# A change to a kernel

A Trainium2 kernel in raw Bass. Each change is traced through the code before it is run; then its result is given, and at the end why.

## The inputs

From the reference program:

~~~python
D_MODEL = 1024
BATCH = 1
SEQ = 1024
DEPTH = 2
GRID_W = 64
CTX_LEN = 256
Q_BLOCK = 128
ROPE_THETA = 10000.0
EPS = 1e-6
N_EVEN = (DEPTH + 1) // 2
N_ODD = DEPTH // 2
A_HEADS = 8
A_Q_LORA = 256
A_KV_LORA = 128
A_NOPE = 64
A_ROPE = 32
A_QK = A_NOPE + A_ROPE
A_V = 64
A_WIDTH = A_HEADS * A_V
B_HEADS = 4
B_D = 64
B_V = 2 * B_D
B_WIDTH = B_HEADS * B_V
E_SIZES = (A_Q_LORA, A_KV_LORA, A_ROPE, A_WIDTH,
           2 * B_HEADS * B_D, 2 * B_HEADS * B_D, B_WIDTH, B_WIDTH)
E_IN = sum(E_SIZES)
E_MIX = A_WIDTH + B_WIDTH
C_HEADS = 8
C_KV_HEADS = 2
C_HD = 128
C_WIDTH = C_HEADS * C_HD
O_SIZES = (C_WIDTH, C_KV_HEADS * C_HD, C_KV_HEADS * C_HD, C_WIDTH)
O_IN = sum(O_SIZES)
kernel_name = 'hybrid_mla_diff_gqa_prefix_trunk'
_drawn_inputs = setup_inputs
def setup_inputs(seed: int = 0) -> dict:
    key = jax.random.key(seed)
    ks = iter(jax.random.split(key, 40))
    def nrm(shape, scale):
        return jax.random.normal(next(ks), shape, jnp.float32) * scale
    def gain(shape):
        return 1.0 + nrm(shape, 0.05)
    D = D_MODEL
    NE, NO = N_EVEN, N_ODD
    inputs = {}
    inputs['x'] = nrm((BATCH, SEQ, D), 1.0)
    inputs['c'] = nrm((BATCH, D), 1.0)
    inputs['ctx'] = nrm((BATCH, CTX_LEN, D), 1.0)
    inputs['c_ctx'] = nrm((D,), 1.0)
    inputs['e_norm_g'] = gain((NE, D))
    inputs['e_w_mod'] = nrm((NE, D, 3 * D), 0.5 * D ** -0.5)
    inputs['e_b_mod'] = nrm((NE, 3 * D), 0.02)
    inputs['e_w_in'] = nrm((NE, D, E_IN), D ** -0.5)
    inputs['a_g_cq'] = gain((NE, A_Q_LORA))
    inputs['a_w_uq'] = nrm((NE, A_Q_LORA, A_HEADS * A_QK), A_Q_LORA ** -0.5)
    inputs['a_g_ckv'] = gain((NE, A_KV_LORA))
    inputs['a_w_ukv'] = nrm((NE, A_KV_LORA, A_HEADS * (A_NOPE + A_V)), A_KV_LORA ** -0.5)
    inputs['a_g_qn'] = gain((NE, A_QK))
    inputs['a_g_kn'] = gain((NE, A_QK))
    inputs['b_g_qn'] = gain((NE, B_D))
    inputs['b_g_kn'] = gain((NE, B_D))
    inputs['b_lam_q1'] = nrm((NE, B_D), 0.1)
    inputs['b_lam_k1'] = nrm((NE, B_D), 0.1)
    inputs['b_lam_q2'] = nrm((NE, B_D), 0.1)
    inputs['b_lam_k2'] = nrm((NE, B_D), 0.1)
    inputs['b_g_out'] = gain((NE, B_V))
    inputs['e_w_out'] = nrm((NE, E_MIX, D), E_MIX ** -0.5)
    inputs['o_norm_g'] = gain((NO, D))
    inputs['o_w_mod'] = nrm((NO, D, 3 * D), 0.5 * D ** -0.5)
    inputs['o_b_mod'] = nrm((NO, 3 * D), 0.02)
    inputs['o_w_in'] = nrm((NO, D, O_IN), D ** -0.5)
    inputs['c_g_qn'] = gain((NO, C_HD))
    inputs['c_g_kn'] = gain((NO, C_HD))
    inputs['o_w_out'] = nrm((NO, C_WIDTH, D), C_WIDTH ** -0.5)
    return inputs
def setup_inputs(seed=0):
    import zlib
    import numpy as np
    out = dict(_drawn_inputs(seed))
    spreads = {}
    factors = {'ctx': 4.675,
     'e_norm_g': 8.0,
     'e_b_mod': 4.424,
     'a_g_cq': 8.0,
     'a_w_uq': 5.027,
     'a_g_ckv': 8.0,
     'a_g_qn': 8.0,
     'a_g_kn': 8.0,
     'b_g_qn': 8.0,
     'b_g_kn': 8.0,
     'b_lam_q1': 8.0,
     'b_lam_q2': 8.0,
     'b_lam_k2': 8.0,
     'b_g_out': 8.0,
     'o_norm_g': 8.0,
     'o_b_mod': 8.0,
     'c_g_qn': 8.0,
     'c_g_kn': 8.0}
    for name, (base, spread) in spreads.items():
        noise = np.random.default_rng([zlib.crc32(name.encode()), seed]).standard_normal(out[name].shape)
        drawn = base * np.exp(spread * noise) if base else spread * noise
        out[name] = __import__('jax').numpy.asarray(drawn.astype(out[name].dtype))
    for name, factor in factors.items():
        out[name] = (out[name] * factor).astype(out[name].dtype)
    return out
~~~

## The kernel

This version passes the check below. Parts that the changes do not touch are left out, as marked.

~~~python
from contextlib import ExitStack
import numpy as np
import concourse.bass as bass
from concourse import mybir
F32 = mybir.dt.float32
F32R = mybir.dt.float32r
ALU = mybir.AluOpType
ACT = mybir.ActivationFunctionType
AX = mybir.AxisListType.X
P = 128
D = 1024
KD = D // P
# ... lines 13 to 47 left out
def setup(nc, A, K, sem, PS):
    with ExitStack() as ctx:
# ... lines 50 to 56 left out
        kinds = {"A": (A_ROPE, A_QK), "B": (B_D, B_D), "C": (C_HD, C_HD)}
# ... lines 58 to 67 left out
        def _(sp):
# ... lines 69 to 72 left out
            for n, (q, k) in {"A": ("a_g_qn", "a_g_kn"), "B": ("b_g_qn", "b_g_kn"),
                              "C": ("c_g_qn", "c_g_kn")}.items():
# ... lines 75 to 129 left out
def plan_project(layer):
    jobs = []
    def mod(l, js):
        for j in js:
            jobs.append(("mod", l, j))
            if j < 4:
                jobs.append(("modT", l, j))
# ... lines 137 to 142 left out
    first = "c0" if layer == 0 else "kv"
    for t in range(NT):
        jobs.append(("row", first, t))
        if t + 2 < NT:
            norm(t + 2)
        if t:
            jobs.append(("rowT", first, t - 1))
    jobs.append(("rowT", first, NT - 1))
    if layer == 0:
        mod(0, (4, 5))
        chunks = ("bq", "bk")
        tiles = range(NT)
    else:
        chunks = ("q0", "q1")
        tiles = range(NCT, NT)
    prev = None
    for c in chunks:
        for t in tiles:
            jobs.append(("row", c, t))
            if prev:
                jobs.append(("rowT",) + prev)
            prev = (c, t)
    jobs.append(("rowT",) + prev)
    if layer == 0:
        for t in range(NT):
            jobs.append(("v", "bv", t))
# ... lines 169 to 175 left out
    for t in range(NT):
        jobs += [("row", "uq", t, 0), ("row", "uq", t, 1)]
        if prev is not None:
# ... lines 179 to 192 left out
def project(nc, A, K, sem, PS, layer):
# ... lines 194 to 215 left out
    for j in jobs:
        if j[0] == "row" and (j[1], j[2]) not in items:
            items.append((j[1], j[2]))
# ... lines 219 to 230 left out
    pieces, piece_of = [], {}
    for c in chunk_order:
# ... lines 233 to 238 left out
        for k, s in enumerate(srcs):
            piece_of[c, k] = len(pieces)
            pieces.append(s)
# ... lines 242 to 247 left out
    if layer == 0:
        m = mod_raws(mods[:4])
        w = chunk_raws("c0")
        for i, x in enumerate(m):
            raws.append(x)
            if i % 4 == 1:
                raws.append(w[i // 4])
# ... lines 255 to 270 left out
    for i, j in enumerate(jobs):
        if j[0] in ("row", "v", "gate"):
            pos.setdefault(j[1], []).append(j)
    seq = ["c0", "bq", "bk", "bv", "ga"] if layer == 0 else ["kv", "q0", "q1", "ga"]
    nxt = {"c0": ["bq"], "bq": ["bk"], "bk": ["bv"], "bv": ["ga"], "ga": ["u", "gb"]} if layer == 0 else \
        {"kv": ["q0"], "q0": ["q1"], "q1": ["ga"], "ga": ["gb"]}
    for c in seq:
        want = [p for n in nxt[c] for p in range(piece_of[n, 0], piece_of[n, 0] + (6 if n == "u" else KD))]
        at = pos[c]
        for k, p in enumerate(want):
            if layer == 0 and c == "ga" and k >= 8:
                split_at.setdefault(at[-1], []).append(p)
            else:
                split_at.setdefault(at[min(k, len(at) - 1)], []).append(p)
    chunk_of = {p: c for (c, _), p in piece_of.items()}
    with ExitStack() as ctx:
# ... lines 287 to 293 left out
        X = sb("x_rows", [P, 2, 768])
# ... lines 295 to 319 left out
        S = {}
        def s(name):
            if name not in S:
                S[name] = sem(L + name)
            return S[name]
# ... lines 325 to 430 left out
        def row_norm(dve, ch, c, t, r):
# ... lines 432 to 459 left out
            if prev is not None:
# ... lines 461 to 474 left out
        def _(sp):
            for i, r in enumerate(raws):
                if i >= RAW:
# ... lines 478 to 480 left out
                    elif o[2] < KD - 1:
# ... lines 482 to 484 left out
                if r[0] == "w":
                    src, n = pieces[r[1]]
# ... lines 487 to 492 left out
        def _(pool):
            def split(p):
# ... lines 495 to 498 left out
                n = pieces[p][1]
# ... lines 500 to 549 left out
        def _(act):
# ... lines 551 to 567 left out
            for j in jobs:
# ... lines 569 to 572 left out
                elif j[0] == "hT":
# ... lines 574 to 582 left out
                elif j[0] == "row":
# ... lines 584 to 596 left out
                    elif c == "uk":
# ... lines 598 to 623 left out
                elif j[0] in ("v", "rowT") and j in e_no:
# ... lines 625 to 629 left out
                elif j[0] == "gate":
# ... lines 631 to 635 left out
                if layer == 0:
                    t = c_split_at.get(j)
                    if t is not None:
# ... lines 639 to 643 left out
                    if t is not None:
                        load_c(act, t)
        @block.vector
        def _(dve):
            ch = Chain(nc, dve, s("chain"))
            x_stats(dve, ch, 0)
            for j in jobs:
# ... lines 651 to 668 left out
                elif j[0] == "modT":
# ... lines 670 to 673 left out
                elif j[0] == "hT":
# ... lines 675 to 695 left out
                elif j[0] == "row":
# ... lines 697 to 712 left out
                elif j[0] == "rowT" and j[1] == "c0":
# ... lines 714 to 720 left out
                elif j[0] in ("v", "rowT"):
# ... lines 722 to 726 left out
                if layer == 0:
                    t = c_split_at.get(j)
                    if t is not None:
# ... lines 730 to 733 left out
        def _(pe):
            def landed(c, k):
                pe.wait_ge(s("w_split"), piece_of[c, k] + 1)
            for j in jobs:
# ... lines 738 to 750 left out
                elif kind == "modT":
# ... lines 752 to 756 left out
                elif kind == "hT":
                    _, t, half = j
                    pe.wait_ge(s("xn"), t + 1)
                    for k in range(4):
                        last = nc.tensor.transpose(bank[:, k * P:(k + 1) * P],
                                                   xt[:, t % 2, (4 * half + k) * P:(4 * half + k + 1) * P], K["idn"][:])
                    last.then_inc(s("job"), 1)
                elif kind == "rowT":
                    c, t = j[1], j[2]
                    r = item_no[c, t]
                    pe.wait_ge(s("y_ready"), r + 1)
                    part = j[3] if len(j) > 3 else 0
                    nb, w = (3, P) if c == "c0" else (4, A_QK) if c in ("uq", "uk") else (2, P) if c == "kv" else (4, P)
                    src = X if c == "c0" else Y
                    for k in range(nb):
                        o = (4 * part + k) * w
                        last = nc.tensor.transpose(bank[0:w, k * P:(k + 1) * P], src[:, r % 2, o:o + w], K["idn"][:])
                    last.then_inc(s("job"), 1)
                elif kind in ("row", "v") and j[1] not in ("uq", "uk"):
                    c, t = j[1], j[2]
                    pe.wait_ge(s("h_low"), 2 * t + 2)
                    n = cols[c][1]
                    tok = slice(t * P, (t + 1) * P)
                    for k in range(KD):
                        if j == pos[c][0]:
                            landed(c, k)
                        w = piece_of[c, k] % WR
                        last = three_passes(nc, bank[:, 0:n], (hh[:, k, tok], hl[:, k, tok]),
                                            (wh[:, w, 0:n], wl[:, w, 0:n]), k == 0, k == KD - 1)
                    last.then_inc(s("job"), 1)
                elif kind == "gate":
                    _, c, jj, a, n = j
                    for k in range(KD):
                        if j == pos[c][0]:
                            landed(c, k)
                        w = piece_of[c, k] % WR
                        cs = slice(jj * P, (jj + 1) * P)
                        last = three_passes(nc, bank[:, 0:n], (wh[:, w, cs], wl[:, w, cs]),
                                            (hh[:, k, a:a + n], hl[:, k, a:a + n]), k == 0, k == KD - 1)
                    last.then_inc(s("job"), 1)
                else:
                    c, t, part = j[1:]
                    if c == "uq" and part == 0:
                        pe.wait_ge(s("c_split"), t + 1)
                    if t == 0:
                        landed("u", 5)
                    ks = (0, 1) if c == "uq" else (2,)
                    n = 384 if c == "uq" else 512
                    for k in ks:
                        w = piece_of["u", 2 * k + part] % WR
                        last = three_passes(nc, bank[:, 0:n], (chh[:, k * P:(k + 1) * P], cll[:, k * P:(k + 1) * P]),
                                            (wh[:, w, 0:n], wl[:, w, 0:n]), k == ks[0], k == ks[-1])
                    last.then_inc(s("job"), 1)
class Unit:
    def __init__(self, it, s, R, kv=None):
        self.it, self.s, self.R, self.kv = it, s, R, kv
    def value(self, a, c=0, per=1):
        return self.it * (a * self.R // per) + (a * (self.s // per) + c)
    def next(self, kv=None):
        return Unit(self.it, self.s + 1, self.R, kv)
    def wait(self, eng, sem, a, c=0, per=1):
        v = self.value(a, c, per)
        if not isinstance(v, int) or v > 0:
            eng.wait_ge(sem, v)
class Plan:
    def __init__(self, kind, layer, ctx_queries):
        self.kind, self.ctx = kind, ctx_queries
        self.maps = 2 if kind == "B" else 1
        self.rows = A_QK if kind == "A" else P
        self.queries = CTX if ctx_queries else 512
        self.keys = CTX if ctx_queries else TOK
        self.QT, self.KT = self.queries // P, self.keys // P
        self.SEG = self.keys // 256
        heads = {"A": A_HEADS, "B": B_HEADS, "C": C_HEADS}[kind]
        self.per_head = 1 if ctx_queries else 2
        self.units = heads * self.per_head
        self.R = 2 if kind == "C" else 4
        self.QS = 4 if ctx_queries else 2
        self.KS = 4 if ctx_queries else 2
        self.ring = 4 if ctx_queries else 5
        if ctx_queries:
# ... lines 838 to 874 stand in the diff
        R, n = self.R, self.units // self.R
        if self.kind == "C":
            segs = [(0, 1, False), (1, 3, True), (3, 4, False), (4, 7, True), (7, 8, False)]
        elif n > 2:
            segs = [(0, 1, False), (1, n - 1, True), (n - 1, n, False)]
        else:
            segs = [(0, n, False)]
        def kv(it0, s):
            return (it0 * R + s) // (R * n // 2) if self.kind == "C" else (s // self.per_head) % self.KS
        for a, b, loop in segs:
            if loop:
                with eng.Fori(a, b) as it:
                    for s in range(R):
                        u = Unit(it, s, R, kv(a, s))
                        yield u, u.next(kv(a, s + 1) if self.kind != "C" else kv(a, s))
            else:
                for it in range(a, b):
                    for s in range(R):
                        u = Unit(it, s, R, kv(it, s))
                        yield u, None if it == n - 1 and s == R - 1 else u.next(kv(it, s + 1))
def attention(nc, A, K, sem, PS, kind, layer, ctx_queries):
    pl = Plan(kind, layer, ctx_queries)
    L = f"{kind}{int(ctx_queries)}_"
    QN, QT, KT, C, NC, maps, ring = pl.queries, pl.QT, pl.KT, pl.C, pl.NC, pl.maps, pl.ring
    rows = pl.rows
    packed = kind == "A"
    n_kv = {"A": A_HEADS, "B": B_HEADS, "C": C_KV}[kind]
    nch = len(pl.chunks)
    with ExitStack() as ctx:
        def sb(name, shape, dt=F32):
            return ctx.enter_context(nc.sbuf_tensor(L + name, shape, dt))
        S = {}
        def s(name):
            if name not in S:
                S[name] = sem(L + name)
            return S[name]
        qh = sb("q_hi", [rows, pl.QS, maps, QN], F32R)
        ql = sb("q_lo", [rows, pl.QS, maps, QN], F32R)
        kh = sb("k_hi", [rows, pl.KS, maps, pl.keys], F32R)
        kl = None if kind == "B" else sb("k_lo", [rows, pl.KS, maps, pl.keys], F32R)
        vh = sb("v_hi", [P, pl.KS, KT, P], F32R)
        vl = None if packed else sb("v_lo", [P, pl.KS, KT, P], F32R)
        prob = sb("prob", [P, 2, maps, QT, pl.keys])
        th = sb("probT_hi", [P, ring, QN], F32R)
        tl = sb("probT_lo", [P, ring, QN], F32R)
        nm = sb("neg_max", [P, 2, maps, QT, NC])
        rs = sb("row_sum", [P, 2, maps, QT, NC])
        fc = sb("factor", [P, 2, maps, QT, NC])
        gn = sb("neg_max_all", [P, maps * QT])
        den = sb("denominator", [P, maps * QT])
        low = sb("out_low", [A_V, QN]) if packed else None
        od = sb("out_rows", [P, 2, QN])
        sc = [PS[:, 2 * b:2 * b + 2, :].rearrange("p a n -> p (a n)") for b in range(2)]
        tbank = [PS[:, 4 + b, :] for b in range(2)]
        obank = [PS[:, 6 + b, :] for b in range(2)]
        vrows = A_V if packed else P
        tok0 = 0 if ctx_queries else CTX
        base_q = 0 if kind == "C" else tok0
        n_qdma = 4 * maps if kind == "B" else 2
        n_kdma = 4 if kind == "B" else 2
        n_vdma = 2
        out_row0 = A_WIDTH if kind == "B" else 0
        out_col0 = 0 if kind == "C" else tok0
        block = ctx.enter_context(nc.Block())
        def q_head(u):
            return u.value(1, 0, pl.per_head)
        def load_q(sp, u):
            sl = u.s % pl.QS
            h = q_head(u)
            c0 = base_q + (0 if ctx_queries else 512 * (u.s % 2))
            cs = slice(c0, c0 + QN)
            q_in = s(f"q_in{sl}")
            for half, dst in (("h", qh), ("l", ql)):
                if kind == "A":
                    sp.dma_start(dst[:, sl, 0, :].bitcast(F32), A["qkA" + half][bass.ds(h, 1), :, cs].rearrange("a p n -> (a p) n"))\
                        .then_inc(q_in, 16)
                elif kind == "C":
                    sp.dma_start(dst[:, sl, 0, :].bitcast(F32), A["qC" + half][bass.ds(h, 1), :, cs].rearrange("a p n -> (a p) n"))\
                        .then_inc(q_in, 16)
                else:
                    for m in range(2):
                        for up in range(2):
                            src = A["qkB" + half][0, bass.ds(h, 1), m * B_D:(m + 1) * B_D, cs]
                            sp.dma_start(dst[up * B_D:(up + 1) * B_D, sl, m, :].bitcast(F32), src.rearrange("a p n -> (a p) n"))\
                                .then_inc(q_in, 16)
        def load_kv(sp, h, sl):
            kv_in = s(f"kv_in{sl}")
            ks = slice(0, pl.keys)
            if kind == "A":
                for half, dst in (("h", kh), ("l", kl)):
                    sp.dma_start(dst[:, sl, 0, :].bitcast(F32), A["qkA" + half][bass.ds(h + A_HEADS, 1), :, ks].rearrange("a p n -> (a p) n"))\
                        .then_inc(kv_in, 16)
                for i, half in enumerate("hl"):
                    sp.dma_start(vh[:, sl, :, i * A_V:(i + 1) * A_V].bitcast(F32),
                                 A["vA" + half].rearrange("(k p) (h n) -> p k h n", p=P, h=A_HEADS)[:, 0:KT, bass.ds(h, 1), :]
                                 .rearrange("p k a n -> p k (a n)")).then_inc(kv_in, 16)
            else:
                if kind == "C":
                    for half, dst in (("h", kh), ("l", kl)):
                        sp.dma_start(dst[:, sl, 0, :].bitcast(F32), A["kC" + half][h, :, ks]).then_inc(kv_in, 16)
                else:
                    for m in range(2):
                        for up, half in enumerate("hl"):
                            src = A["qkB" + half][1, bass.ds(h, 1), m * B_D:(m + 1) * B_D, ks]
                            sp.dma_start(kh[up * B_D:(up + 1) * B_D, sl, m, :].bitcast(F32), src.rearrange("a p n -> (a p) n"))\
                                .then_inc(kv_in, 16)
                nh = C_KV if kind == "C" else B_HEADS
                for half, dst in (("h", vh), ("l", vl)):
                    sp.dma_start(dst[:, sl, :, :].bitcast(F32),
                                 A["v" + kind + half].rearrange("(k p) (h n) -> p k h n", p=P, h=nh)[:, 0:KT, bass.ds(h, 1), :]
                                 .rearrange("p k a n -> p k (a n)")).then_inc(kv_in, 16)
        kv_dmas = 16 * (n_kdma + n_vdma)
        def wait_q(eng, u):
            eng.wait_ge(s(f"q_in{u.s % pl.QS}"), u.value(16 * n_qdma, 16 * n_qdma, pl.QS))
        def wait_kv(eng, u):
            if kind == "C":
                eng.wait_ge(s(f"kv_in{u.kv}"), kv_dmas)
            else:
                eng.wait_ge(s(f"kv_in{u.kv}"), u.value(kv_dmas, kv_dmas, pl.per_head * pl.KS))
        @block.sync
        def _(sp):
            for n in range(min(pl.KS, n_kv)):
                if n == 0:
                    load_q(sp, Unit(0, 0, pl.R))
                load_kv(sp, n, n)
            for n in range(1, pl.QS):
                load_q(sp, Unit(0, n, pl.R))
            def store(u):
                u.wait(sp, s("o_out"), 1, 1)
                h = q_head(u)
                c0 = out_col0 + (0 if ctx_queries else 512 * (u.s % 2))
                dst = A[f"oT{layer}"].rearrange("(h n) t -> h n t", n=vrows)[bass.ds(h + out_row0 // vrows, 1), :, c0:c0 + QN]
                sp.dma_start(dst.rearrange("a n t -> (a n) t"), od[0:vrows, u.s % 2, :]).then_inc(s(f"o_st{u.s % 2}"), 16)
            def loads(u):
                v = Unit(u.it, u.s + pl.QS, pl.R)
                known = isinstance(u.it, int)
                if not known or u.it * pl.R + u.s + pl.QS < pl.units:
                    u.wait(sp, s("scored"), C, C)
                    load_q(sp, v)
                if kind != "C" and u.s % pl.per_head == 0:
                    h1 = u.value(1, pl.KS - 1, pl.per_head)
                    first = known and u.it == 0 and u.s == 0
                    if not first and (not known or h1 < n_kv):
                        u.wait(sp, s("multiplied"), KT, 0)
                        load_kv(sp, h1, (u.s // pl.per_head + pl.KS - 1) % pl.KS)
            for u, nxt in pl.walk(sp):
                loads(u)
                store(u)
            for b in range(2):
                sp.wait_ge(s(f"o_st{b}"), 16 * (pl.units // 2))
        def probs_of(u, m, q, k0, n):
            return prob[:, u.s % 2, m, q, k0:k0 + n]
        def chunk_views(buf, pieces):
            n = pieces[0][2]
            return [(q, k0, n, buf[:, i * n:(i + 1) * n]) for i, (q, k0, n) in enumerate(pieces)]
        def both(eng, step):
            first = Unit(0, 0, pl.R, 0)
# ... lines 1032 to 1038 stand in the diff
                    step(u, nxt, part)
# ... lines 1040 to 1046 stand in the diff
                    if i == 0:
                        wait_q(pe, nxt)
                        wait_kv(pe, nxt)
                    nxt.wait(pe, s("exped"), C, i - 1)
                    buf = sc[(nxt.s * C + i) % 2]
                    sl = nxt.s % pl.QS
                    for q, k0, n, view in chunk_views(buf, pieces):
                        qs = slice(q * P, (q + 1) * P)
                        for o in range(0, n, 512):
                            w = min(512, n - o)
                            ks = slice(k0 + o, k0 + o + w)
                            out = view[:, o:o + w]
                            if kind == "B":
                                nc.tensor.matmul(out, ql[:, sl, m, qs], kh[:, nxt.kv, m, ks], start=True, stop=False)
                                last = nc.tensor.matmul(out, qh[:, sl, m, qs], kh[:, nxt.kv, m, ks], start=False, stop=True)
                            else:
                                last = three_passes(nc, out, (qh[:, sl, 0, qs], ql[:, sl, 0, qs]),
                                                    (kh[:, nxt.kv, 0, ks], kl[:, nxt.kv, 0, ks]), True, True)
                    last.then_inc(s("scored"), 1)
                elif what == "T":
                    seg = i // 2
                    if seg < pl.dve_segs:
                        u.wait(pe, s("norm_dve"), pl.dve_segs, seg + 1)
                    else:
                        u.wait(pe, s("norm_pool"), pl.SEG - pl.dve_segs, seg - pl.dve_segs + 1)
                    u.wait(pe, s("split"), KT, i - 1)
                    bank = tbank[i % 2]
                    for q in range(QT):
                        last = nc.tensor.transpose(bank[:, q * P:(q + 1) * P], probs_of(u, 0, q, i * P, P), K["idn"][:])
                    last.then_inc(s("turned"), 1)
                elif what == "PV":
                    u.wait(pe, s("split"), KT, i + 1)
                    if i == 0:
                        u.wait(pe, s("o_out"), 1, -1)
                    r = (u.s * KT + i) % ring
                    out = obank[u.s % 2][:, 0:QN]
                    if packed:
                        def full():
                            return nc.tensor.matmul(out, vh[:, u.kv, i, :], th[:, r, :], start=i == 0, stop=i == KT - 1)
                        def top():
                            return nc.tensor.matmul(out[0:A_V], vh[:, u.kv, i, 0:A_V], tl[:, r, :], start=False, stop=False)
                        if i == 0:
                            full()
                            last = top()
                        else:
                            top()
                            last = full()
                    else:
                        last = three_passes(nc, out, (vh[:, u.kv, i, :], vl[:, u.kv, i, :]), (th[:, r, :], tl[:, r, :]),
                                            i == 0, i == KT - 1)
                    last.then_inc(s("multiplied"), 1)
            both(pe, step)
# ... lines 1099 to 1105 stand in the diff
                    if i == 0:
# ... lines 1107 to 1122 stand in the diff
                    nc.scalar.activation(f, f, ACT.Exp).then_inc(s("diff_exp"), 1)
                elif what == "OUT":
                    b = u.s % 2
                    u.wait(act, s("multiplied"), KT, KT)
                    if packed:
                        u.wait(act, s("o_out"), 1, 0)
                        nc.scalar.activation(low[:], obank[b][A_V:P, 0:QN], ACT.Copy).then_inc(s("o_low"), 1)
                    else:
                        u.wait(act, s(f"o_st{b}"), 16, 0, 2)
                        nc.scalar.activation(od[:, b, :], obank[b][:, 0:QN], ACT.Copy).then_inc(s("o_out"), 1)
            both(act, step)
# ... lines 1134 to 1140 stand in the diff
                    c = min(i // 4, NC - 1)
                    if maps == 1 and i < pl.dve_segs:
                        return
                    if i == (0 if maps == 2 else pl.dve_segs):
                        u.wait(pool, s("factors"), 1, 1)
                        pool.sem_inc(s("pool_went_on"), 1)
                    for q in range(QT):
                        for m in range(maps if i >= pl.fused_segs else 1):
                            v = probs_of(u, m, q, 256 * i, 256)
                            last = nc.gpsimd.tensor_scalar(v, v, fc[:, u.s % 2, m, q, c:c + 1], 1.0, ALU.mult, ALU.mult)
                    last.then_inc(s("norm_pool"), 1)
            both(pool, step)
        @block.vector
# ... lines 1154 to 1160 stand in the diff
                    nxt.wait(dve, s("scored"), C, i + 1)
                    n = pieces[0][2]
                    view = sc[(nxt.s * C + i) % 2][:, 0:n * len(pieces)].rearrange("p (q n) -> p q n", n=n)
                    q0 = pieces[0][0]
                    nc.vector.tensor_reduce(nm[:, nxt.s % 2, m, q0:q0 + len(pieces), c], view, AX, ALU.max,
                                            negate=True).then_inc(s("maxed"), 1)
                elif what == "T":
                    u.wait(dve, s("high"), KT, i + 1)
                    r = (u.s * KT + i) % ring
                    nc.vector.tensor_tensor(tl[:, r, :], tbank[i % 2][:, 0:QN], th[:, r, :].bitcast(F32),
                                            ALU.subtract).then_inc(s("split"), 1)
                elif what in ("N", "N0"):
                    if what == "N0":
                        u = nxt
                    c = min(i // 4, NC - 1)
                    if i >= pl.dve_segs:
                        return
                    if i == 0:
                        u.wait(dve, s("factors"), 1, 1)
                    if maps == 2:
                        u.wait(dve, s("norm_pool"), pl.SEG, i + 1)
                    if maps == 2 and i >= pl.fused_segs:
                        v0, v1 = (prob[:, u.s % 2, m, :, 256 * i:256 * i + 256] for m in range(2))
                        nc.vector.tensor_tensor(v0, v0, v1, ALU.add).then_inc(s("norm_dve"), 1)
                        return
                    for q in range(QT):
                        v = probs_of(u, 0, q, 256 * i, 256)
                        if maps == 2:
                            last = nc.vector.scalar_tensor_tensor(v, probs_of(u, 1, q, 256 * i, 256),
                                                                  fc[:, u.s % 2, 1, q, c:c + 1], v, ALU.mult, ALU.add)
                        else:
                            last = nc.vector.tensor_scalar(v, v, fc[:, u.s % 2, 0, q, c:c + 1], None, ALU.mult)
# ... lines 1193 to 1210 stand in the diff
                        link(nc.vector.reciprocal(den[:], den[:]))
                        last = nc.vector.tensor_tensor(flat[2], flat[2], den[:].unsqueeze(2).to_broadcast([P, mq, NC]),
                                                       ALU.mult)
                    else:
                        last = nc.vector.reciprocal(flat[2], flat[1])
                    if maps == 2:
                        link(last)
                        f1 = fc[:, b, 1].rearrange("p q c -> p (q c)")
                        last = nc.vector.tensor_scalar(f1, f1, K["neglam"][:], None, ALU.mult)
                    last.then_inc(s("factors"), 1)
                    assert k[0] == per, (k, per)
                elif what == "OUT" and packed:
                    b = u.s % 2
                    u.wait(dve, s("o_low"), 1, 1)
                    u.wait(dve, s(f"o_st{b}"), 16, 0, 2)
                    nc.vector.tensor_tensor(od[0:A_V, b, :], obank[b][0:A_V, 0:QN], low[:], ALU.add)\
                        .then_inc(s("o_out"), 1)
            both(dve, step)
def out_project(nc, A, K, sem, PS, layer, out):
    L = f"o{layer}_"
    tiles = NT if layer == 0 else NT - NCT
    R = 2
    n_out = tiles * P
    w_out = A["e_w_out"] if layer == 0 else A["o_w_out"]
    KB = A_WIDTH // P
    with ExitStack() as ctx:
        def sb(name, shape, dt=F32):
            return ctx.enter_context(nc.sbuf_tensor(L + name, shape, dt))
        S = {}
        def s(name):
            if name not in S:
                S[name] = sem(L + name)
            return S[name]
        wh = sb("w_hi", [P, KD, D], F32R)
        wl = sb("w_lo", [P, KD, D], F32R)
        raw = sb("raw", [P, 4, D])
        o = sb("o", [P, 2, KD, P])
        g = sb("g", [P, 2, KD, P])
        y = sb("y", [P, KD, P])
        yh = sb("y_hi", [P, 2, KD, P], F32R)
        yl = sb("y_lo", [P, 2, KD, P], F32R)
        xt = sb("x", [P, 2, D])
        res = sb("res", [P, 2, D])
        gb = sb("gate_rows", [P, 2, D])
        if layer == 0:
            ob = sb("o_b", [P, n_out])
            sq = sb("o_sq", [P, n_out])
            ones = sb("ones", [P, P])
            var = sb("b_var", [P, NT, B_HEADS])
            rstd = sb("b_rstd", [P, NT, B_HEADS])
            diag = sb("b_diag", [P, B_HEADS, P])
            gout = sb("b_gain", [P, 1])
            VAR = PS[:, 5, 0:NT * B_HEADS].rearrange("p (t h) -> p t h", h=B_HEADS)
        block = ctx.enter_context(nc.Block())
        def walk(eng):
            n = tiles // R
            for a, b, loop in [(0, 2, False), (2, n - 1, True), (n - 1, n, False)] if layer == 0 else \
                    [(0, 1, False), (1, n - 1, True), (n - 1, n, False)]:
                if loop:
                    with eng.Fori(a, b) as it:
                        for q in range(R):
                            yield Unit(it, q, R), Unit(it, q - 1, R), Unit(it, q + 1, R)
                else:
                    for it in range(a, b):
                        for q in range(R):
                            yield (Unit(it, q, R), Unit(it, q - 1, R) if it or q else None,
                                   Unit(it, q + 1, R) if it < n - 1 or q < R - 1 else None)
        last_tiles = [Unit(tiles // R - 1, q, R) for q in range(R)]
        def side(u):
            return 0 if layer == 0 and isinstance(u.it, int) and u.it * R + u.s < NCT else 1
        @block.sync
        def _(sp):
            def store(u):
                u.wait(sp, s("added"), 1, 1)
                sp.dma_start(out[bass.ds(u.value(P, 0), P), :], res[:, u.s % 2]).then_inc(s(f"st{u.s % 2}"), 16)
            def load(u):
                b = u.s % 2
                tok = u.value(P, 0)
                u.wait(sp, s("y_made"), 1, -1)
                sp.dma_start(o[:, b], A[f"oT{layer}"].rearrange("(k p) t -> p k t", p=P)[:, :, bass.ds(tok, P)])\
# ... lines 1291 to 1329 left out
        def _(pool):
# ... lines 1331 to 1337 left out
            for u, prev, _ in walk(pool):
                if prev is not None:
# ... lines 1340 to 1342 left out
        def _(act):
# ... lines 1344 to 1356 left out
            for u, prev, _ in walk(act):
# ... lines 1358 to 1363 left out
                if prev is None:
# ... lines 1365 to 1367 left out
        def _(dve):
# ... lines 1369 to 1396 left out
            for u, prev, nxt in walk(dve):
# ... lines 1398 to 1413 left out
                if nxt is not None:
                    make_diag(nxt)
                if prev is None:
# ... lines 1417 to 1423 left out
        def _(pe):
# ... lines 1425 to 1440 left out
            for u, prev, nxt in walk(pe):
# ... lines 1442 to 1444 left out
                for n in range(2):
                    for k in range(KD):
                        if prev is None and n == 0:
# ... lines 1448 to 1451 left out
                    if n == 0 and nxt is not None:
                        spread(nxt)
                last.then_inc(s("projected"), 1)
def trunk(nc, A, out, debug=None):
    def scratch(name, shape, dt=F32):
        A[name] = nc.dram_tensor(name, shape, dt, kind="Internal").ap()
    for half in "hl":
# ... lines 1459 to 1477 left out
    with ExitStack() as ctx:
        taken = []
        def sem(name):
            taken.append(nc.alloc_semaphore(name=name))
# ... lines 1482 to 1485 left out
        PS = ctx.enter_context(nc.psum_tensor("psum", [P, 8, 512], F32))
        steps = [
# ... lines 1488 to 1495 left out
            lambda: attention(nc, A, K, sem, PS, "C", 1, False),
# ... lines 1497 to 1514 left out
def kernel(**inputs):
# ... lines 1516 to 1522 left out
    for n, dim in (("A", A_ROPE), ("B", B_D), ("C", C_HD)):
# ... lines 1524 to 1530 left out
~~~

## The check

Each version is built for the chip and then run in the instruction-level simulator with its race detector on. The run must end, and the outputs must be finite and agree with the reference within bounds. A version can fail by a data race, a semaphore race, a deadlock, NaN or inf, wrong values, a read of memory that it has not written, or a refusal by the build. The simulator fills memory that was never written with NaN and refuses most reads of bytes that still belong to an earlier tile. The race detector takes semaphore waits and drains, with what follows from them, as order. Queue order serves between TensorE's matmuls and transposes, except in the row-tile case below; on another engine it does not order a compute instruction's write after an earlier compute instruction's read, whatever the distance. It also counts as data races, when nothing orders them, two engines on one PSUM bank and 32-partition quadrant, reads included; two matmuls from different row tiles of one tiling mode into one bank and quadrant; and two Pool instructions in which different Q7 cores both read or both write the same 16 partitions, the cores being counted from each operand's start partition. A wait on an engine's compute instruction covers its earlier compute instructions. Most reads of SBUF or PSUM bytes last written under another tensor's name are refused, padding included.

## Change 1, to the kernel above

~~~diff
--- before.py
+++ after.py
@@ -838,37 +838,46 @@
             self.chunks = [([(q, 0, 256) for q in range(2)], 0)]
             self.NC = 1
         else:
-            self.chunks = [([(q, 0, 1024)], 0) for q in range(4)] + [([(q, 1024, 256) for q in range(4)], 1)]
+            self.chunks = [([(q, 1024, 256) for q in range(4)], 1)] + [([(q, 0, 1024)], 0) for q in range(4)]
             self.NC = 2
         self.C = len(self.chunks) * self.maps
-        self.dve_segs = self.SEG if self.maps == 2 or ctx_queries else 1
+        self.dve_segs = self.SEG if self.maps == 2 or ctx_queries else 0
+        self.stat_parts = (0, 1) if self.NC > 1 else (1,)
         self.fused_segs = 1
         if ctx_queries:
             self.new = [1] * self.C + [0] * (self.KT - self.C)
         elif self.maps == 1:
-            self.new = [1, 1, 0, 1, 0, 1, 0, 1, 0, 0]
+            self.new = [1, 1, 0, 1, 0, 1, 1, 0, 0, 0]
         else:
-            self.new = [2, 1, 1, 1, 2, 1, 1, 1, 0, 0]
+            self.new = [1, 1, 1, 1, 2, 1, 1, 1, 1, 0]
         assert len(self.new) == self.KT and sum(self.new) == self.C
     def parts(self, has_next):
-        out = []
+        out, after = [], []
         j = 0
         for kt in range(self.KT):
             new = range(j, j + self.new[kt]) if has_next else ()
             for i in new:
                 out += [("S", i), ("M", i)]
             out.append(("T", kt))
+            out += after[:1]
+            after = after[1:]
             for i in new:
-                out.append(("E", i))
+                wide = len(self.chunks[i % len(self.chunks)][0]) > 2
+                out.append(("E", i, 0) if wide else ("E", i))
+                if wide:
+                    after.append(("E", i, 1))
             j += len(new)
             if new and j == self.C:
-                out += [("STAT", 0), ("N0", 0)]
+                after += [("STAT", p) for p in self.stat_parts] + [("N0", 0)]
             if kt % 2 == 0 and kt // 2 + 1 < self.SEG:
                 out.append(("N", kt // 2 + 1))
             if kt >= 2:
                 out.append(("PV", kt - 2))
         for kt in range(max(0, self.KT - 2), self.KT):
+            out += after[:1]
+            after = after[1:]
             out.append(("PV", kt))
+        out += after
         out.append(("OUT", 0))
         return out
     def walk(self, eng):
@@ -1032,7 +1041,8 @@
             for j in range(C):
                 for part in ("S", "M", "E"):
                     step(None, first, (part, j))
-            step(None, first, ("STAT", 0))
+            for p in pl.stat_parts:
+                step(None, first, ("STAT", p))
             step(None, first, ("N0", 0))
             for u, nxt in pl.walk(eng):
                 for part in pl.parts(nxt is not None):
@@ -1040,7 +1050,7 @@
         @block.tensor
         def _(pe):
             def step(u, nxt, part):
-                what, i = part
+                what, i = part[:2]
                 if what == "S":
                     m, jj = divmod(i, nch)
                     pieces, _ = pl.chunks[jj]
@@ -1099,7 +1109,7 @@
         @block.scalar
         def _(act):
             def step(u, nxt, part):
-                what, i = part
+                what, i = part[:2]
                 if what == "E":
                     m, jj = divmod(i, nch)
                     pieces, c = pl.chunks[jj]
@@ -1107,16 +1117,21 @@
                         nxt.wait(act, s("turned"), KT, -KT)
                     nxt.wait(act, s("maxed"), C, i + 1)
                     b = nxt.s % 2
-                    for q, k0, n, view in chunk_views(sc[(nxt.s * C + i) % 2], pieces):
+                    views = chunk_views(sc[(nxt.s * C + i) % 2], pieces)
+                    half = part[2] if len(part) > 2 else None
+                    if half is not None:
+                        views = views[2 * half:2 * half + 2]
+                    for q, k0, n, view in views:
                         last = nc.scalar.activation(probs_of(nxt, m, q, k0, n), view, ACT.Exp,
                                                     bias=nm[:, b, m, q, c:c + 1], accum_out=rs[:, b, m, q, c:c + 1])
-                    last.then_inc(s("exped"), 1)
+                    if half != 0:
+                        last.then_inc(s("exped"), 1)
                 elif what == "T":
                     u.wait(act, s("turned"), KT, i + 1)
                     u.wait(act, s("multiplied"), KT, i + 1 - ring)
                     r = (u.s * KT + i) % ring
                     nc.scalar.activation(th[:, r, :], tbank[i % 2][:, 0:QN], ACT.Copy).then_inc(s("high"), 1)
-                elif what == "STAT" and NC > 1:
+                elif what == "STAT" and i == 0:
                     nxt.wait(act, s("diff"), 1, 1)
                     b = nxt.s % 2
                     f = fc[:, b].rearrange("p m q c -> p (m q c)")
@@ -1134,7 +1149,7 @@
         @block.gpsimd
         def _(pool):
             def step(u, nxt, part):
-                what, i = part
+                what, i = part[:2]
                 if what == "N0":
                     what, u = "N", nxt
                 if what == "N":
@@ -1154,7 +1169,7 @@
         def _(dve):
             per = (4 if NC > 1 else 0) + (maps - 1)
             def step(u, nxt, part):
-                what, i = part
+                what, i = part[:2]
                 if what == "M":
                     m, jj = divmod(i, nch)
                     pieces, c = pl.chunks[jj]
@@ -1193,18 +1208,21 @@
                     last.then_inc(s("norm_dve"), 1)
                 elif what == "STAT":
                     b = nxt.s % 2
-                    k = [0]
+                    k = [1 if i == 1 and NC > 1 else 0]
                     def link(ins):
                         k[0] += 1
                         ins.then_inc(s("chain"), 1)
                         nxt.wait(dve, s("chain"), per, k[0])
-                    nxt.wait(dve, s("exped"), C, C)
                     flat = [t[:, b].rearrange("p m q c -> p (m q) c") for t in (nm, rs, fc)]
                     mq = maps * QT
-                    if NC > 1:
+                    if i == 0:
+                        nxt.wait(dve, s("maxed"), C, C)
                         link(nc.vector.tensor_reduce(gn[:], flat[0], AX, ALU.min))
                         nc.vector.tensor_tensor(flat[2], gn[:].unsqueeze(2).to_broadcast([P, mq, NC]), flat[0],
                                                 ALU.subtract).then_inc(s("diff"), 1)
+                        return
+                    nxt.wait(dve, s("exped"), C, C)
+                    if NC > 1:
                         nxt.wait(dve, s("diff_exp"), 1, 1)
                         link(nc.vector.tensor_tensor(flat[1], flat[1], flat[2], ALU.mult))
                         link(nc.vector.tensor_reduce(den[:], flat[1], AX, ALU.add))
~~~

### Trace

1. The hunks, in order.
- Plan: the 4x256 chunk (keys 1024..1279, c=1) becomes chunk 0. `dve_segs` becomes 0 for A and C without context queries. `stat_parts` is new, and both `new` lists change.
- `parts`: the wide chunk's E is split into halves. The second half, the STAT parts and N0 pass through the queue `after`.
- `both`: the prologue runs every STAT part.
- PE, ACT, Pool, DVE: `part[:2]`.
- ACT: E takes half of the views, `exped` rises on the last half only, and STAT runs for `i == 0`.
- DVE: STAT is cut in two. Part 0 touches `gn`, `nm`, `fc`, `chain`, `diff`; part 1 touches `rs`, `den`, `fc`, `chain`, `factors`.

2. Counts. One map: C=5, KT=10, `[1,1,0,1,0,1,1,0,0,0]` sums to 5. Two maps: C=10, `[1,1,1,1,2,1,1,1,1,0]` sums to 10. Both have 10 entries, so the asserts hold. With context queries KT=2, C=1 or 2, and the chunk has two pieces, so `wide` is false. NC=1 gives `stat_parts` = (1,), and NC is set before that line.

3. `parts` by hand, one map.
- kt0: S0 M0 T0 E(0,0) N1.
- kt1: S1 M1 T1 E(0,1) E1.
- kt2: T2 N2 PV0.
- kt3: S2 M2 T3 E2 PV1.
- kt4: T4 N3 PV2.
- kt5: S3 M3 T5 E3 PV3.
- kt6: S4 M4 T6 E4 N4 PV4.
- kt7: T7 STAT0 PV5.
- kt8: T8 STAT1 PV6.
- kt9: T9 N0 PV7.
- Tail: PV8, PV9, OUT.

Nothing is lost or doubled.

4. Two maps. kt4 emits S4 M4 S5 M5 T4 E4 E(5,0), and kt5 emits S6 M6 T5 E(5,1) E6. Chunk 9 is at kt8, with E9 after T8. Then come T9 STAT0 PV7, STAT1 PV8, N0 PV9, OUT. `i % 5 == 0` marks 0 and 5, which are the wide chunks. For the last unit `new` is empty, so `after` stays empty.

5. Can a score buffer be overwritten between the halves? S(i) waits for `exped` at C·unit+i-1. S2 needs the value 1, which E(0,1) alone raises (`if half != 0`). For two maps S7 needs 6, which includes E(5,1). The halves read views 0,1 (first bank of the pair) and 2,3 (second bank). M1 meanwhile reads the other pair. A wait on the second half covers the first. The transition between units is S0 waiting for E3 of the unit before, in the buffer of the other parity from E4, since C=5 alternates; for C=10, E8 and S0 share parity and E8 is what it waits for. Closed by `nxt.wait(pe, s("exped"), C, i - 1)`.

6. Can those waits cycle? Each S needs an E from an earlier kt: S5 at kt4 needs E3 (kt3), S6 at kt5 needs E4 (kt4), S7 at kt6 needs E(5,1) (kt5), S9 at kt8 needs E7 (kt6). ACT reaches those after T(kt-1), whose `turned` PE has already issued. ACT's T also needs `multiplied` at kt+1-5, which is PV(kt-5), while PE has passed PV(kt-3). DVE's M(i) precedes T(kt) and needs only S(i). No cycle.

7. Do chunk labels still match? M writes `nm[..., q0:q0+len, c]` with the chunk's own c, and E uses the same c for bias and `rs`. Normalisation takes `c = min(i // 4, NC - 1)`: segments 0..3 use c=0 (keys 0..1023), segment 4 uses c=1. Every (m,q,c) cell is written before STAT1. The prologue passes two-item parts, so `half` is None and all four views run.

8. `dve_segs` = 0. Pool no longer returns at i=0. There it waits for `factors`, then scales four q blocks and raises `norm_pool`; N0..N4 give five per unit. PE waits `norm_pool` with `SEG - dve_segs` = 5 and seg+1, so T0 needs 1 and T8 needs 5. DVE returns at `i >= pl.dve_segs`, so nobody scales twice. Nothing waits on `norm_dve` here, and no printed attention line waits on `pool_went_on`. Operands are SBUF, all starting at partition 0, so Q7 cores keep to their own partitions. `factors` follows DVE's wait for `exped` C, so the ACT writes of `prob` precede Pool.

9. A wait went away: DVE's N at i=0 used to wait for `factors`. Does `den` now have an unordered rewrite? The last `tensor_tensor` of unit v reads `den` and raises `factors`; STAT1 of v+1 rewrites it. Between them DVE runs T of v, waiting on `high`, which ACT raises after `turned`, which PE raises after `norm_pool`, which Pool raises after `factors`. That chain orders it.

10. STAT0 on DVE. It reads `nm` written by M on the same queue. The Trainium skill's VectorE page says the pipeline drain does not make a same-engine read-after-write safe. The new line `nxt.wait(dve, s("maxed"), C, C)` covers every M, and waits only on increments already issued, so it cannot hang. The `gn` reduce is linked before its reader. The next unit's `gn` write follows the old read through `diff`, `diff_exp` and STAT1's wait.

11. Does the earlier write to `fc[:, b]` overtake readers of unit v-2? DVE has finished T9 of v-2, which through `high` and `turned` needs all five segments normalised (`norm_pool`, or `norm_dve` for two maps, whose DVE steps themselves wait on `norm_pool`). All readers are done. `nm` of v-2 was read by E, covered by `exped` C, and by STAT0, covered by `diff_exp`. `rs` and `prob` are rewritten by E(v) only after its i=0 wait for `turned` at KT·(v-1), counting units before v-1, v-2 included; E(0,1) comes later on ACT.

12. `chain`: per=4 for one map. STAT0 links to 1; STAT1 starts at k=1 and links multiply 2, reduce 3, reciprocal 4. Two maps add one: 5 = per. NC=1 starts at 0 and ends at maps-1. The assert lies after STAT0's return, so it holds each time.

13. STAT across engines. ACT's STAT0 sits at kt7 (kt9 for two maps) and waits for `diff` from DVE's STAT0 in the same place, which needs nothing later. DVE's STAT1 then waits for `diff_exp` and `exped` C, both issued earlier on ACT. Pool's N0 waits for `factors`; PE's next T0 waits for Pool. OUT on ACT waits for `multiplied`, whose PVs do not depend on N0. With context queries part 1 alone runs, and ACT skips it by `i == 0`. No cycle.

14. Weighing. No fault was found in counts, PSUM banks, reuse or the scale mapping. The riskiest access is DVE's rewrite of `den` without its former `factors` wait, closed by `u.wait(dve, s("high"), KT, i + 1)` through PE's `norm_pool` wait. Next is the reuse of the wide score buffer, closed by `exped` on the second half. The forecast is that the version passes.

Verdict before the run: it passes the check (chance of passing: 92 in 100).

### Result

The version passed the check.

## Why change 1 passed

A near version failed with a data race:

~~~text
PsumBankConflict: PSUM bank conflict (core 0): Activation READ(psum) and the earlier DVE READ(psum) both use PSUM bank 1, partitions 0-31, and nothing orders them: the earlier instruction is DVE instruction #747 and engine Activation is only synchronized with DVE instructions through #744.
Prior Instruction I-8370 : DVE TensorReduce wait:S[B0_scored]>=13 out=[dt.float32@B0_neg_max_set+18:[[32, 128], [2, 1]]] in=[dt.float32@psum_set:[[4096, 128], [1024, 1], [1, 1024]]] op=AluOpType.max axis=AxisListType.X negate=True  update:S[B0_maxed]++1
[cut]
~~~

From that version to this one:

~~~diff
--- before.py
+++ after.py
@@ -850,5 +850,5 @@
             self.new = [1, 1, 0, 1, 0, 1, 1, 0, 0, 0]
         else:
-            self.new = [2, 1, 1, 1, 2, 1, 1, 1, 0, 0]
+            self.new = [1, 1, 1, 1, 2, 1, 1, 1, 1, 0]
         assert len(self.new) == self.KT and sum(self.new) == self.C
     def parts(self, has_next):
~~~

The fragile place is the wide score chunk, whose exp is now cut in two.
- Only the second half raises the semaphore: `if half != 0: last.then_inc(s("exped"), 1)`.
- PE's `nxt.wait(pe, s("exped"), C, i - 1)` counts increments and does not identify them. The second half must therefore come before any later chunk's E on ACT.

With `[1, 1, 1, 1, 2, 1, 1, 1, 1, 0]`, kt0 emits E(0,0). kt1 pops E(0,1) from `after` before E1. The pair at kt4 ends with the wide chunk 5, so E(5,1) precedes E6.

The near list began with 2. kt0 then emitted E(0,0) and E1, and E(0,1) came after them. E1 supplied the count S2 waits for.

The message fits this. `B0_scored>=13` is unit 1, chunk 2 (10+2+1), read from `sc[0]`, which is banks 0 and 1. The unnamed Activation read of bank 1 is E(0,1) by the printed code: its views 2 and 3 lie there, E(0,0) reads only bank 0, E1 reads the other pair, and E2 waits for M2. E(0,1) waits for `maxed` of chunk 0, and E1 before it for chunk 1, but nothing on ACT by then waits for M2. By the same order PE's S2 also overwrites the scores before E(0,1) reads them, since ACT's T1 ahead of E(0,1) waits for PE's T1, which follows S2 (inferred from the code).

The counting rule comes from the code. The bank rule comes from the message and the Trainium skill's PSUM page.

The trace in hindsight. The forecast was right. Step 5 decided it: S2 needs an `exped` count that E(0,1) raises. That holds because E(0,1) precedes E1, an order step 3 lists for one map. For two maps, step 4 expands kt4 and kt5 but not kt0 and kt1, where the near version broke. Step 2 checked only that the list has 10 entries and sums to 10, and both hold for the near list as well. Step 14 ranked the `den` rewrite above this hazard, and the near run puts the danger in the score buffer. The pass supports the closures on `den`, `chain` and the moved `factors` wait in the simulator; it settles nothing about the chip.

To carry over. When one consumer step is split and only its last half raises a counting semaphore, check in every schedule list that no later step's increment on that engine comes before the deferred half.
